# A change to a kernel

A Trainium2 kernel in raw Bass. Each change is traced through the code before it is run; then its result is given, and at the end why.

## The inputs

From the reference program:

~~~python
D_MODEL = 2048
BATCH = 1
SEQ = 256
DEPTH = 2
MIX_WIDTH = D_MODEL
A_HEAD_DIM = 64
A_WIDTH = 3 * D_MODEL // 8
A_Q_HEADS = A_WIDTH // A_HEAD_DIM
A_KV_HEADS = A_Q_HEADS // 3
A_GROUP = A_Q_HEADS // A_KV_HEADS
A_KV_WIDTH = A_KV_HEADS * A_HEAD_DIM
WINDOW = 128
ATTN_BLOCK = 128
ROPE_THETA = 500000.0
ROT_DIM = A_HEAD_DIM // 4
B_WIDTH = D_MODEL // 4
B_CONV_WIDTH = 31
C_HEAD_DIM = 128
C_HEADS = (MIX_WIDTH - A_WIDTH - B_WIDTH) // C_HEAD_DIM
C_WIDTH = C_HEADS * C_HEAD_DIM
C_CONV_WIDTH = 4
CHUNK = 64
EPS = 1e-6
MAX_POS_OFFSET = 4096
COL_SPLITS = (A_WIDTH, A_KV_WIDTH, A_KV_WIDTH, A_WIDTH,
              2 * B_WIDTH, B_WIDTH,
              3 * C_WIDTH, C_HEADS, C_HEADS, C_WIDTH)
IN_COLS = sum(COL_SPLITS)
EXPAND = 2
D_INNER = EXPAND * D_MODEL
PLE_DIM = 256
N_MIXERS = 2
POOL_WINDOWS = (2, 4, 8, 16)
N_POOL_GROUPS = len(POOL_WINDOWS)
POOL_GROUP_DIM = D_INNER // N_POOL_GROUPS
LRU_HEADS = 16
LRU_BLOCK = D_INNER // LRU_HEADS
CONV_WIDTH = 4
def setup_inputs(seed=0):
    out = dict(first_inputs(seed))
    for name, value in second_inputs(seed + 1).items():
        if name != "x":
            out[name + "_2"] = value
    return out
def setup_inputs(seed=0):
    import zlib
    import numpy as np
    out = dict(_drawn_inputs(seed))
    spreads = {}
    factors = {'norm_w': 2.894,
     'q_norm_w': 8.0,
     'k_norm_w': 8.0,
     'sinks': 18.051,
     'b_conv_b': 5.075,
     'b_ln_w': 8.0,
     'b_ln_b': 8.0,
     'b_pw_b': 6.482,
     'c_onorm_w': 5.056,
     'conv_b_2': 26.952,
     'lru_ba_2': 194.001,
     'lru_bx_2': 64.0,
     'g_ple_in_2': 32.84,
     'g_pre_2': 6.934,
     'g_post_2': 8.0,
     'pool_b_2': 8.0,
     'pool_scale_2': 8.0,
     'lru_wa_2': 4.732,
     'g_ple_out_2': 8.0}
    for name, (base, spread) in spreads.items():
        noise = np.random.default_rng([zlib.crc32(name.encode()), seed]).standard_normal(out[name].shape)
        drawn = base * np.exp(spread * noise) if base else spread * noise
        out[name] = __import__('jax').numpy.asarray(drawn.astype(out[name].dtype))
    for name, factor in factors.items():
        out[name] = (out[name] * factor).astype(out[name].dtype)
    return out
~~~

## The kernel

This version passes the check below. Parts that the changes do not touch are left out, as marked.

~~~python
import numpy as np
import concourse.bass as bass
from concourse import mybir
from contextlib import ExitStack
F32 = mybir.dt.float32
F32R = mybir.dt.float32r
I32 = mybir.dt.int32
ALU = mybir.AluOpType
ACT = mybir.ActivationFunctionType
AX = mybir.AxisListType
T = 256
NRAW = 5
# ... lines 13 to 123 left out
def table_order():
    first = ["eps", "norm_w", "ones", "ident", "invf", "b_conv_w", "b_conv_b", "c_conv_w", "c_a_log", "c_dt_bias"]
    return first + [n for n in list(const_columns()) + CHAN + ROW if n not in first]
def column_table():
    at, n = {}, 0
    const = const_columns()
    for name in table_order():
        at[name] = n
        n += const[name].shape[1] if name in const else int(np.prod(SHAPE[name])) // (128 if name in CHAN else 1)
    return at, n
class Signals:
# ... lines 135 to 137 left out
        self.at = {}
        self.bank = {}
# ... lines 140 to 146 left out
    def to(self, name, *key):
        return self.sem[name], self.at[name, key] if self.final else 1
# ... lines 149 to 159 left out
    def wait_ge(self, sem, value):
        if self.seen.get(id(sem), 0) < value:
            self.seen[id(sem)] = value
            self.e.wait_ge(sem, value)
def rest(n):
    for _ in range(n):
# ... lines 166 to 177 left out
    def begin(g, first=False):
# ... lines 179 to 181 left out
def program(nc, wall, tab, pos_d, pT_d, xin, xT_d, gpost_d, gplo_d, xsave, out):
# ... lines 183 to 188 left out
    with ctx:
# ... lines 190 to 215 left out
        PS = ctx.enter_context(nc.psum_tensor("PS", [128, 4096], F32))
        K = Signals(nc, ctx)
        up, to = K.up, K.to
# ... lines 219 to 245 left out
        def sbank(*key):
            i = K.bank.get(key, 0)
            return PS[:, 2048 + 512 * i:2560 + 512 * i]
        ident, ones = tbl("ident"), tbl("ones")
# ... lines 250 to 259 left out
        KB, EG, DS, DI, KD = (sc(o0 + 1536 * k, 1536) for k in range(5))
        SS, VN = CK[:, 0:768], KB[:, 0:768]
        UU, TT_, XX = sc(0, 1536), sc(1536, 1536), sc(3072, 1536)
        TC, UC, XC = TT_[:, 0:768], TT_[:, 768:1536], XX[:, 0:768]
        RV, RW, U2, WT, OC = KB, CV, TT_, XX, DS
# ... lines 265 to 276 left out
        UCS = (Q[:, 15372:16396], Q[:, 20512:21536])
# ... lines 278 to 291 left out
        def six(ap):
            return ap[:, 0:384].rearrange("p (u c) -> p u c", u=6)
# ... lines 294 to 296 left out
        for c, ch in enumerate(chunks):
            count[ch[0], ch[1]] = c
        za_end = {}
        for c, (name, l, k0, nk, c0, n) in enumerate(chunks):
# ... lines 301 to 303 left out
        lru_end = max(c for c, ch in enumerate(chunks) if ch[0] == "w_in_2" and ch[1] == 1)
        pool_end = max(c for c, ch in enumerate(chunks) if ch[0] == "w_in_2" and ch[1] == 0)
# ... lines 306 to 309 left out
        for c, (name, l, k0, nk, c0, n) in enumerate(chunks):
# ... lines 311 to 313 left out
        def sync(e, w):
# ... lines 315 to 317 left out
            for c, (name, l, k0, nk, c0, n) in enumerate(chunks):
                if c == 12:
                    e.dma_start(TB[:, NM:], tab[:, NM:]).then_inc(*up("tab", by=16))
                if c == 8:
                    e.dma_start(TB[:, NH:NM], tab[:, NH:NM]).then_inc(*up("near", by=16))
# ... lines 323 to 338 left out
        def tensor(e, w):
# ... lines 340 to 342 left out
            def mm(o, l, r, start=True, stop=True):
                return e.matmul(o, l, r, start=start, stop=stop, skip_group_check=True)
# ... lines 345 to 364 left out
            class Group:
                def __init__(self, src, ready, ncols, mode, nk):
# ... lines 367 to 369 left out
                    self.bank = [bank(self.g, b) for b in range(4 if mode == "wide" else 2)]
                def feed(self, kts=None, col=0, half=None):
                    c = here["c"]
                    name, l, k0, nk, c0, n = chunks[c]
                    if c in split_no:
                        s = split_no[c] % NSPL
                        hi, lo = (v[:, i, 0:nk * n].rearrange("p (k n) -> p k n", k=nk)
                                  for v, i in ((WH, s), (WL, c % NRAW)))
                        w.wait_ge(*to("lo", c))
# ... lines 379 to 384 left out
                    for kl, kt in enumerate(kts):
# ... lines 386 to 390 left out
                        elif self.mode == "wide":
                            passes = ((lo, x[:, 0]), (hi, x.rearrange("p k t -> p (k t)")))
                        else:
                            passes = ((lo, x[:, 0]), (hi, x[:, 1]), (hi, x[:, 0]))
                        for n_p, (wt, s) in enumerate(passes):
                            first = self.done == 0 and n_p == 0
                            last = self.done == self.nk - 1 and n_p == len(passes) - 1
                            end = kl == nk - 1 and n_p == len(passes) - 1
                            if self.mode == "wide":
                                for j in range(4):
                                    i = mm(self.bank[j][:, 512 - s.shape[1]:512], wt[:, kl, 128 * j:128 * j + 128], s,
                                           start=first, stop=last)
                            elif self.mode == "cm":
                                for j in range(self.ncols // 128):
                                    i = mm(self.bank[j // 2][:, 256 * (j % 2):256 * (j % 2) + 256],
                                           wt[:, kl, col + 128 * j:col + 128 * j + 128], s,
                                           start=first and j % 2 == 0, stop=last)
                            else:
                                for j in range(2):
                                    i = mm(self.bank[j][:, 0:self.ncols], s[:, 128 * j:128 * j + 128],
                                           wt[:, kl, col:col + self.ncols], start=first, stop=last)
# ... lines 412 to 416 left out
                        for _ in range(4 * (kl + 1) // nk - 4 * kl // nk):
# ... lines 418 to 420 left out
                def halves(self, l):
                    c = here["c"]
                    name, _, k0, nk, c0, n = chunks[c]
                    hi, lo = (v[:, i, 0:nk * n].rearrange("p (k n) -> p k n", k=nk)
                              for v, i in ((WH, split_no[c] % NSPL), (WL, c % NRAW)))
                    w.wait_ge(*to("lo", c))
                    for j in range(2):
                        for kl in range(nk):
                            x = self.src(k0 + kl)
                            for n_p, (wt, s) in enumerate(((lo, x[:, 0]), (hi, x[:, 1]), (hi, x[:, 0]))):
                                i = mm(self.bank[j][:, 0:n], s[:, 128 * j:128 * j + 128], wt[:, kl], start=False,
# ... lines 432 to 435 left out
                    for _ in range(4):
# ... lines 437 to 446 left out
            def turn(n, i, *ready):
                w.wait_ge(*to(*ready))
                for k in (4 * i, 4 * i + 2):
                    b = side(("norm", n, k), ("norm_a", n, "xt", k + 1) if n in (1, 2) and i < 3 else
                             ("norm_v", n, "hl", k + 1))
                    for j in range(2):
                        for t in range(2):
                            c = 128 * (k + j)
                            o = e.transpose(b[:, 256 * j + 128 * t:256 * j + 128 * t + 128], X[:, t, c:c + 128], ident)
                    o.then_inc(*up("norm_p", n, k))
            def first_opening():
                g = Group(from_h, lambda kt: [hl_of(0, kt)], 512, "cm", 16)
                b = side(("norm", 0, "rb"), ("norm_a", 0, "rb"))
                for i in range(8):
                    g.feed()
                    w.wait_ge(*to("norm_a", 0, "sq", i))
                    for k in (2 * i, 2 * i + 1):
                        o = mm(b[:, 0:256], ones, SQ0[:, k, :], start=(k == 0), stop=(k == 15))
                o.then_inc(*up("norm_p", 0, "rb"))
            def factors():
                w.wait_ge(*to("near"))
                w.wait_ge(*to("norm_a", 0, "rb"))
                b = side(("norm", 0, "sm"), ("norm_v", 0, "sm"))
                for t in range(2):
                    o = e.transpose(b[:, 128 * t:128 * t + 128], RBT[:, 128 * t:128 * t + 128], ident)
                o.then_inc(*up("norm_p", 0, "sm"))
            def opening(n, *steps, mode="cm"):
                def factors():
# ... lines 475 to 477 left out
                    mm(b[:, 0:256], ones, SM[:, 704:960]).then_inc(*up("norm_p", n, "rb"))
# ... lines 479 to 486 left out
            def decays(l):
# ... lines 488 to 490 left out
                mm(b[:, 0:12], tbl("cum"), gs[:, 12:24])
                mm(b[:, 16:28], ones, gs[:, 12:24], start=False).then_inc(*up("dn_p", l, "gc"))
                for k in range(3):
                    b = side(("dn", l, "eg", k), ("dn_v", l, "di", k), ("dn_a", l, "eg", k))
                    for j in range(4):
                        u = 4 * k + j
                        i = mm(b[:, 128 * j:128 * j + 128], gs[:, 12 + u:13 + u].to_broadcast([128, 128]),
                               tbl("cum"), start=(j == 0))
                    i.then_inc(*up("dn_p", l, "eg", k))
            def delta_net(l):
# ... lines 501 to 503 left out
                for k in range(6):
                    b = side(("dn", l, "ss", k), ("dn_a", l, "ln", k))
                    mm(b, ones, sq[:, 512 * k:512 * k + 512]).then_inc(*up("dn_p", l, "ss", k))
                yield from rest(11)
                for k in range(3):
                    b = side(("dn", l, "bt", k), ("dn_v", l, "kb", k))
                    for j in range(4):
                        u = 4 * k + j
                        i = mm(b[:, 128 * j:128 * j + 128], gs[:, u:u + 1].to_broadcast([128, 128]), ident,
                               start=(j == 0))
                    i.then_inc(*up("dn_p", l, "bt", k))
                yield from rest(8)
                for k in range(3):
                    for which, rhs_ in (("kk", KB), ("kq", CQ)):
                        b = side(("dn", l, which, k), ("dn_v", l, which, k))
                        w.wait_ge(*to("dn_v", l, "kb", 2))
                        for j in range(4):
                            us = slice(128 * (4 * k + j), 128 * (4 * k + j) + 128)
                            i = mm(b[:, 128 * j:128 * j + 128], CK[:, us], rhs_[:, us], start=(j == 0))
                        i.then_inc(*up("dn_p", l, which, k))
                    yield
                yield from rest(2)
                lo, hi = slice(0, 64), slice(64, 128)
# ... lines 527 to 535 stand in the diff
                    for rows, at, near, wide, first in blocks(k):
                        i = mm(b[rows, at], UU[rows, wide], ident[rows, rows], start=first)
                    i.then_inc(*up("dn_p", l, "tu", k))
                yield
                w.wait_ge(*to("dn_a", l, "cs", 3))
                w.wait_ge(*to("dn_a", l, "cs", 4))
                for src, which in ((CV, "tv"), (CK, "tk")):
                    for k in range(3):
                        b = side(("dn", l, which, k), ("dn_v", l, which, k))
                        for j in range(4):
                            us = slice(128 * (4 * k + j), 128 * (4 * k + j) + 128)
                            i = e.transpose(b[:, 128 * j:128 * j + 128], src[:, us], ident)
                        i.then_inc(*up("dn_p", l, which, k))
                    yield from rest(2)
# ... lines 550 to 557 stand in the diff
                    if m == 4:
                        w.wait_ge(*to("dn_a", l, "tu", 1))
                    else:
# ... lines 561 to 580 stand in the diff
                for k in range(2):
                    b = side(("dn", l, "x", 128, k), ("dn_v", l, "x", 128, k))
                    for u in range(6 * k, 6 * k + 6):
                        i = mm(b[hi, 64 * (u % 6):64 * (u % 6) + 64], DS[lo, 128 * u + 64:128 * u + 128],
                               TC[lo, 64 * u:64 * u + 64], start=(u % 6 == 0))
                    i.then_inc(*up("dn_p", l, "x", 128, k))
                upper_of_lower(64)
                yield from rest(2)
                for k in range(2):
                    w.wait_ge(*to("dn_v", l, "x", 128, k))
                    w.wait_ge(*to("dn_a", l, "u", 64, k))
                    b = side(("dn", l, "u", 128, k), ("dn_v", l, "u", 128, k))
                    for u in range(6 * k, 6 * k + 6):
                        i = mm(b[lo, 64 * (u % 6):64 * (u % 6) + 64], XC[hi, 64 * u:64 * u + 64],
                               UU[hi, 128 * u + 64:128 * u + 128], start=(u % 6 == 0))
                    i.then_inc(*up("dn_p", l, "u", 128, k))
                yield from rest(2)
                w.wait_ge(*to("dn_v", l, "u", 128, 1))
                for k in range(3):
                    b = side(("dn", l, "uv", k), ("dn_a", l, "uv", k))
                    for j in range(4):
                        us = slice(128 * (4 * k + j), 128 * (4 * k + j) + 128)
                        i = mm(b[:, 128 * j:128 * j + 128], UU[:, us], RV[:, us], start=(j == 0))
                    i.then_inc(*up("dn_p", l, "uv", k))
                for k in range(2):
                    b = side(("dn", l, "wk", k), ("dn_a", l, "wk", k))
                    for h in range(3 * k, 3 * k + 3):
                        us = slice(256 * h + 128, 256 * h + 256)
                        i = mm(b[:, 128 * (h % 3):128 * (h % 3) + 128], RW[:, us], UU[:, us], start=(h % 3 == 0))
                    i.then_inc(*up("dn_p", l, "wk", k))
                yield from rest(2)
                def of(t, h):
                    return slice(256 * h + 128 * t, 256 * h + 128 * t + 128)
                w.wait_ge(*to("dn_a", l, "uv", 2))
                for k in range(2):
                    b = side(("dn", l, "kv", k), ("dn_a", l, "s", k))
                    for h in range(3 * k, 3 * k + 3):
                        i = mm(b[:, 128 * (h % 3):128 * (h % 3) + 128], KD[:, of(0, h)], U2[:, of(0, h)],
                               start=(h % 3 == 0))
                    i.then_inc(*up("dn_p", l, "kv", k))
                for k in range(2):
                    b = side(("dn", l, "o", 0, k), ("dn_a", l, "o", 0, k))
                    for h in range(3 * k, 3 * k + 3):
                        i = mm(b[:, 128 * (h % 3):128 * (h % 3) + 128], U2[:, of(0, h)], DI[:, of(0, h)],
# ... lines 625 to 628 left out
                for k in range(2):
                    b = side(("dn", l, "ws", k), ("dn_v", l, "vn", k))
                    for h in range(3 * k, 3 * k + 3):
                        i = mm(b[:, 128 * (h % 3):128 * (h % 3) + 128], WT[:, of(1, h)], SS[:, 128 * h:128 * h + 128],
# ... lines 633 to 636 left out
                for k in range(2):
                    b = side(("dn", l, "o", 1, k), ("dn_a", l, "o", 1, k))
                    for h in range(3 * k, 3 * k + 3):
                        o = b[:, 128 * (h % 3):128 * (h % 3) + 128]
                        hs = slice(128 * h, 128 * h + 128)
                        mm(o, SS[:, hs], CQ[:, of(1, h)], start=(h % 3 == 0), stop=False)
                        i = mm(o, VN[:, hs], DI[:, of(1, h)], start=False)
# ... lines 644 to 646 left out
                for k in range(3):
                    b = side(("dn", l, "on", k), ("dn_a", l, "on", k))
                    mm(b, ones, DI[:, 512 * k:512 * k + 512]).then_inc(*up("dn_p", l, "on", k))
            def conformer(l):
# ... lines 651 to 653 left out
                for m in range(4):
                    i = mm(b[:, 0:256], ones, ACC[:, m, :], start=(m == 0), stop=(m == 3))
# ... lines 656 to 659 left out
                for m in range(4):
                    i = mm(b[:, 0:256], ones, CFT[:, 256 * m:256 * m + 256], start=(m == 0), stop=(m == 3))
                i.then_inc(*up("cf_p", l, "var"))
                yield
            def attention(l):
# ... lines 665 to 670 left out
                for k in range(5):
                    b = side(("at", l, "qt", k), ("at_a", l, "qt", k))
                    for j in range(2):
                        n = 2 * k + j
                        for t in range(2):
                            src = q4[:, t, 2 * n:2 * n + 2, :].rearrange("p a d -> p (a d)") if n < 6 else \
                                kr[:, t, n - 6, :, :].rearrange("p r d -> p (r d)")
                            i = e.transpose(b[:, 256 * j + 128 * t:256 * j + 128 * t + 128], src, ident)
                    i.then_inc(*up("at_p", l, "qt", k))
                yield from rest(3)
                def scores(q):
                    w.wait_ge(*to("at_a", l, "qt", 4))
                    for h in range(4 * q, 4 * q + 4):
                        b = side(("at", l, "s", h), ("at_v", l, "s", h))
                        b0 = 64 * (h % 2)
                        mm(b[:, 0:128], qt[b0:b0 + 64, h // 2, 0:128], kt2[b0:b0 + 64, h // 3, 0:128])
                        mm(b[:, 128:384], qt[b0:b0 + 64, h // 2, 128:256], kt2[b0:b0 + 64, h // 3, 0:256],
                           start=False).then_inc(*up("at_p", l, "s", h))
                def turned(q):
                    w.wait_ge(*to("at_v", l, "p", q))
                    for n in range(3 * q, 3 * q + 3):
                        b = side(("at", l, "turn", n), ("at_a" if n % 2 else "at_v", l, "turn", n))
                        for j in range(4):
                            u = 4 * n + j
                            i = e.transpose(b[:, 128 * j:128 * j + 128], AP_[:, 128 * u:128 * u + 128], ident)
                        i.then_inc(*up("at_p", l, "turn", n))
# ... lines 697 to 700 left out
                turned(0)
# ... lines 702 to 704 left out
                turned(1)
                yield from rest(8)
                turned(2)
# ... lines 708 to 712 left out
                for n in range(3):
                    b = side(("at", l, "av", n), ("at_v", l, "av", n))
                    for j in range(2):
                        for q in range(2):
                            h = 4 * n + 2 * j + q
                            o = b[64 * q:64 * q + 64, 256 * j:256 * j + 256]
                            vs = slice(64 * (h // 3), 64 * (h // 3) + 64)
                            mm(o[:, 0:128], av[:, 0, vs], s3[:, h, 0:128], start=(j == 0))
                            mm(o[:, 128:256], av[:, 0, vs], s3[:, h, 128:256], start=False, stop=False)
                            i = mm(o[:, 128:256], av[:, 1, vs], s3[:, h, 256:384], start=False)
                    i.then_inc(*up("at_p", l, "av", n))
                yield
            def block1(l):
# ... lines 726 to 734 left out
                dc = begin(decays(l), first=True)
                for _ in range(3):
                    proj(l, 512)
                finish(dc)
                dn = begin(delta_net(l), first=True)
# ... lines 740 to 755 left out
                for g in (ga, gb):
                    for _ in range(3):
# ... lines 758 to 785 left out
            def pool_layer():
                assert here["g"] + 1 == POOL_G[0]
                def load_u(g):
                    if g:
                        proj(2, 512, "wide")
                    else:
                        opening(2, (3, "ev_v", 39))
                    proj(2, 512, "wide")
                load_u(0)
                for g in range(4):
                    proj(2, 512, "wide")
                    proj(2, 512, "wide")
                    if g > 0:
                        out_part(0, g - 1)
                    for i in range(2):
                        Group(lambda kt: D[:, kt], lambda kt: [("d_v", g, kt // 4)], 512, "wide",
# ... lines 802 to 805 left out
            def lru_layer():
                def gates(n):
# ... lines 808 to 814 left out
                    for k0 in (0, 4):
                        wt = W[:, c % NRAW, :].rearrange("p (k n) -> p k n", k=8)[:, k0:k0 + 4, :]
                        for kl in range(2):
                            for h in range(2):
                                for j in range(2):
                                    i = mm(bank(g, k0 // 2 + h)[:, 256 * j:256 * j + 256],
# ... lines 821 to 827 left out
                    for _ in range(4):
# ... lines 829 to 833 left out
                for n in range(8):
                    if n < 7:
                        proj(4, 512, "wide")
                        proj(4, 512, "wide")
# ... lines 838 to 842 left out
                proj(4, 512, "wide")
                out_part(1, 3, halves=2)
            def post(l, n):
# ... lines 846 to 854 left out
                for _ in range(3):
# ... lines 856 to 864 left out
        def scalar(e, w):
# ... lines 866 to 876 left out
            def high(c):
# ... lines 878 to 883 left out
                e.activation(WH[:, s % NSPL, 0:m], W[:, c % NRAW, 0:m], ACT.Copy).then_inc(*up("hi", c))
# ... lines 885 to 921 left out
            def turned(n, k, dst, *name):
                w.wait_ge(*to("norm_p", n, k))
                for j in range(2):
                    act(dst[:, k + j, :], sbank("norm", n, k)[:, 256 * j:256 * j + 256], ACT.Copy,
                        "norm_a", n, *name, k + j, scale=TB[:, gain[n] + k + j:gain[n] + k + j + 1], lag=j)
# ... lines 927 to 976 left out
            def decays(l, g4):
# ... lines 978 to 988 left out
                for k in range(3):
                    cs = slice(512 * k, 512 * k + 512)
# ... lines 991 to 1082 left out
            def attention(l):
# ... lines 1084 to 1108 left out
                def turned(q):
                    for n in range(3 * q, 3 * q + 3):
                        if n % 2:
                            w.wait_ge(*to("at_p", l, "turn", n))
                            act(AS[:, 512 * n:512 * n + 512], sbank("at", l, "turn", n), ACT.Copy,
                                "at_a", l, "turn", n)
# ... lines 1115 to 1231 left out
            def load_gain(l, i):
                cs = slice(512 * i, 512 * i + 512)
                e.dma_start(GP[:, cs], gpost_d[l:l + 1, cs].to_broadcast([128, 512])).then_inc(
# ... lines 1235 to 1391 left out
            def post(l, n):
# ... lines 1393 to 1418 left out
                def sigmoid(i, t, gi):
                    cs = slice(512 * i, 512 * i + 512)
                    act(O[:, t, cs], bank(gi, t), ACT.Sigmoid, *(("ev_a", gi) if t else ("post_a", "sg", l, i)),
# ... lines 1422 to 1451 left out
        def vector(e, w):
# ... lines 1453 to 1463 left out
            def tt(o, a, b, op, *sig, lag=0):
                before(lag)
                e.tensor_tensor(o, a, b, op).then_inc(*after(sig))
# ... lines 1467 to 1487 left out
            def low(c):
# ... lines 1489 to 1491 left out
                w.wait_ge(*to("hi", c))
                e.tensor_tensor(WL[:, c % NRAW, 0:m], W[:, c % NRAW, 0:m], WH[:, s % NSPL, 0:m].bitcast(F32),
                                ALU.subtract).then_inc(*up("lo", c))
            def tick(again=False):
# ... lines 1496 to 1498 left out
                for _ in range(4):
                    pump()
            def group(n):
                for _ in range(n):
# ... lines 1503 to 1506 left out
            def total(sid):
# ... lines 1508 to 1510 left out
                reduce(SM[:, 8:10], SM[:, 0:8].rearrange("p (t g) -> p t g", t=2), ALU.add, "norm_v", "sum", sid)
            gain = {0: AT["norm_w"], 1: AT["norm_w"] + 16, 2: AT["g_pre_2"], 3: AT["g_ple_in_2"],
                    4: AT["g_pre_2"] + 16, 5: AT["g_ple_in_2"] + 16}
            def lower(n, i):
                for k in range(4 * i, 4 * i + 4):
                    w.wait_ge(*to("norm_a", n, "hh", k | 1))
                    stt(HL[:, k, :], sbank("norm", n, k - k % 2)[:, 256 * (k % 2):256 * (k % 2) + 256],
# ... lines 1518 to 1542 left out
            def first_opening():
# ... lines 1544 to 1546 left out
                for _ in range(3):
# ... lines 1548 to 1552 left out
            def opening(n, sid):
# ... lines 1554 to 1561 left out
                for t in range(2):
                    ts(DIAG[:, t, :], ident, SM[:, 10 + t:11 + t], None, ALU.mult, None,
                       *(("norm_v", n, "diag") if t else ()), lag=t)
                for _ in range(1 if n == 4 else 2):
                    tick()
                w.wait_ge(*to("norm_p", n, "rb"))
                copy(RBT[:, :], sbank("norm", n, "rb")[:, 0:256], "norm_v", n, "rb")
# ... lines 1569 to 1575 left out
            def summed(dst, g):
                w.wait_ge(*to("ev_a", g))
                for b in range(2):
                    tt(dst(b), dst(b), sums(g, b, 1), ALU.add, lag=b)
                for b in range(2):
                    tt(dst(b), dst(b), rb(2), ALU.mult, *(("ev_v", g) if b else ()), lag=1)
            def rope_tables():
                posf, ang, kk = SM[:, 12:14], SM[:, 16:32], SM[:, 32:48]
                w.wait_ge(*to("near"))
# ... lines 1585 to 1592 left out
                for shift, add, dst in ((0.0, 0.0, ROPE[:, 0:16]), (0.25, float(np.float32(np.pi / 2)), ROPE[:, 16:32])):
                    ts(kk, ang, float(1 / (2 * np.pi)), shift, ALU.mult, ALU.add)
                    ts(kk, kk, MAGIC, None, ALU.add, None)
                    ts(kk, kk, -MAGIC, None, ALU.add, None)
                    stt(dst, kk, -C1, ang, ALU.mult, ALU.add)
                    stt(dst, kk, -C2, dst, ALU.mult, ALU.add)
                    stt(dst, kk, -C3, dst, ALU.mult, ALU.add)
                    ts(dst, dst, add, lim, ALU.add, ALU.min)
                    ts(dst, dst, -lim, None, ALU.max, None, *(("norm_v", "rope") if shift else ()))
            def softplus(o, x, s, n, *ready):
                e_, z, q = s[:, 0:n], s[:, n:2 * n], s[:, 2 * n:3 * n]
                w.wait_ge(*to(*ready))
                ts(z, e_, 2.0, None, ALU.add, None)
# ... lines 1606 to 1610 left out
                for k in (15, 13, 11, 9, 7, 5, 3):
                    stt(e_, e_, 1.0 / k, q, ALU.add, ALU.mult)
                yield
                stt(e_, e_, 1.0, z, ALU.add, ALU.mult)
                ts(e_, e_, 2.0, None, ALU.mult, None)
                stt(o, x, 0.0, e_, ALU.max, ALU.add)
            def taps(l, i, n):
# ... lines 1618 to 1620 left out
                for k in range(3):
                    for m in range(n):
                        wk = TB[:, wo + 18 * k + 4 * i + m:wo + 18 * k + 4 * i + m + 1]
                        end = ("dn_v", l, "tap", i) if k == 2 and m == n - 1 else ()
                        stt(CT[:, 4 * i + m, :], RAW[:, 4 * i + m, k:k + 256], wk, CT[:, 4 * i + m, :], ALU.mult,
                            ALU.add, *end, lag=n - 1 if k else m)
                        yield
            bt, gcs, gls, kdw = gs[:, 0:12], gs[:, 36:48], gs[:, 48:60], gs[:, 72:84]
            def decays(l):
                w.wait_ge(*to("dn_a", l, "th"))
                ts(bt, gs[:, 84:96], 0.5, 0.5, ALU.mult, ALU.add, "dn_v", l, "beta")
                w.wait_ge(*to("tab"))
                a3 = gs[:, 132:144].rearrange("p (h t) -> p h t", h=6)
                tt(a3, a3, row("c_dt_bias", l).unsqueeze(2).to_broadcast([128, 6, 2]), ALU.add, "dn_v", l, "adt")
# ... lines 1635 to 1640 left out
                copy(pair(gs[:, 36:60]), pair(sbank("dn", l, "gc")[:, 0:32])[:, :, 0:12], "dn_v", l, "gc")
                tt(kdw, gls, gcs, ALU.subtract, "dn_v", l, "kdw")
                for k in range(3):
                    w.wait_ge(*to("dn_p", l, "eg", k))
                    for j in range(4):
                        u = 4 * k + j
                        ts(DI[:, 128 * u:128 * u + 128], sbank("dn", l, "eg", k)[:, 128 * j:128 * j + 128],
# ... lines 1648 to 1651 left out
            def delta_net(l):
# ... lines 1653 to 1660 left out
                tt(u12(DS), u12(DI), tbl("strict").unsqueeze(1).to_broadcast([128, 12, 128]), ALU.mult)
# ... lines 1662 to 1664 left out
                for k in range(3):
                    cs = slice(512 * k, 512 * k + 512)
                    w.wait_ge(*to("dn_p", l, "bt", k))
                    tt(KB[:, cs], CK[:, cs], sbank("dn", l, "bt", k), ALU.mult, "dn_v", l, "kb", k, lag=k)
                yield from rest(4)
                for k in range(3):
                    cs = slice(512 * k, 512 * k + 512)
                    w.wait_ge(*to("dn_p", l, "kk", k))
                    tt(DS[:, cs], sbank("dn", l, "kk", k), DS[:, cs], ALU.mult, "dn_v", l, "kk", k)
                    w.wait_ge(*to("dn_p", l, "kq", k))
                    tt(DI[:, cs], sbank("dn", l, "kq", k), DI[:, cs], ALU.mult, "dn_v", l, "kq", k, lag=1)
                    tt(quad(UU[:, cs]), quad(DS[:, cs]), tbl("lv2").unsqueeze(1).to_broadcast([128, 4, 128]), ALU.mult,
                       lag=1)
                    tt(quad(UU[:, cs]), quad(UU[:, cs]), ident.unsqueeze(1).to_broadcast([128, 4, 128]), ALU.add,
# ... lines 1679 to 1684 left out
                    return v[:, 4 * k:4 * k + 4].unsqueeze(2).to_broadcast([128, 4, 128])
                for k in range(3):
                    cs = slice(512 * k, 512 * k + 512)
                    w.wait_ge(*to("dn_p", l, "tv", k))
                    tt(quad(RV[:, cs]), quad(sbank("dn", l, "tv", k)), per(bt, k), ALU.mult, "dn_v", l, "tv", k, lag=k)
                yield from rest(2)
                w.wait_ge(*to("dn_a", l, "kdw"))
                for k in range(3):
                    cs = slice(512 * k, 512 * k + 512)
                    w.wait_ge(*to("dn_p", l, "tk", k))
                    for t, dst, v, sig in ((1, RW, gs[:, 60:72], ()), (0, KD, kdw, ("dn_v", l, "tk", k))):
                        tt(heads(dst)[:, 2 * k:2 * k + 2, t, :], quad(sbank("dn", l, "tk", k))[:, t::2, :],
                           v.rearrange("p (h t) -> p h t", t=2)[:, 2 * k:2 * k + 2, t].unsqueeze(2).to_broadcast(
                               [128, 2, 128]), ALU.mult, *sig, lag=2 * k + 1 - t)
                yield from rest(2)
                for m in LEVELS[:-1]:
                    for k in range(2):
                        w.wait_ge(*to("dn_p", l, "x", m, k))
                        tt(six(XC[:, 384 * k:384 * k + 384]), six(sbank("dn", l, "x", m, k)),
                           tbl(f"lv{m}", 64).unsqueeze(1).to_broadcast([128, 6, 64]), ALU.mult, "dn_v", l, "x", m, k,
# ... lines 1705 to 1714 stand in the diff
                    copy(XC[64:128, 384 * k:384 * k + 384], sbank("dn", l, "x", 128, k)[64:128, 0:384],
                         "dn_v", l, "x", 128, k, lag=k)
                yield from rest(2)
                for k in range(2):
                    w.wait_ge(*to("dn_p", l, "u", 128, k))
                    copy(corner(UU, 0, 1)[:, 6 * k:6 * k + 6, :], six(sbank("dn", l, "u", 128, k)[0:64, :]),
                         "dn_v", l, "u", 128, k, lag=k)
                yield from rest(2)
                yield from rest(6)
                w.wait_ge(*to("dn_a", l, "uv", 2))
                for k in range(2):
                    w.wait_ge(*to("dn_p", l, "ws", k))
                    tt(three(VN[:, 384 * k:384 * k + 384]), heads(U2)[:, 3 * k:3 * k + 3, 1, :],
                       three(sbank("dn", l, "ws", k)), ALU.subtract, "dn_v", l, "vn", k, lag=k)
                yield from rest(9)
                w.wait_ge(*to("dn_a", l, "onr"))
                stt(OC, OC, TB[:, AT["c_onorm_w"] + l:AT["c_onorm_w"] + l + 1], KD, ALU.mult, ALU.mult)
                yc = Y[:, 10:16, :].rearrange("p i c -> p (i c)")
                w.wait_ge(*to("dn_a", l, "zc", 1))
                tt(yc, yc, OC, ALU.mult, "dn_v", l, "y")
            def conformer(l):
# ... lines 1736 to 1739 left out
                ts(yb, yb, 0.5, 0.5, ALU.mult, ALU.add)
# ... lines 1741 to 1743 left out
                for k in range(30):
                    for m in range(4):
                        wk = TB[:, wo + 4 * k + m:wo + 4 * k + m + 1]
                        end = ("cf_v", l, "taps") if k == 29 and m == 3 else ()
                        stt(ACC[:, m, :], HB[:, m, k:k + 256], wk, ACC[:, m, :], ALU.mult, ALU.add, *end,
# ... lines 1749 to 1754 left out
                stt(ACC, sbank("cf", l, "mu")[:, 0:256].unsqueeze(1).to_broadcast([128, 4, 256]), -1.0 / 512, ACC,
                    ALU.mult, ALU.add, "cf_v", l, "mu")
# ... lines 1757 to 1760 left out
            def attention(l):
                qk3 = QK.rearrange("p (n d) -> p n d", d=64)
                w.wait_ge(*to("at_a", l, "sq"))
                reduce(sm[:, 0:32], SQ.rearrange("p (n d) -> p n d", d=64), ALU.add, "at_v", l, "ss")
# ... lines 1765 to 1785 left out
                tt(x2, r4[2], r4[3], ALU.add, lag=1)
# ... lines 1787 to 1795 left out
                def scores(q):
                    hs = slice(4 * q, 4 * q + 4)
                    for h in range(4 * q, 4 * q + 4):
                        w.wait_ge(*to("at_p", l, "s", h))
                        stt(s3[:, h, :], sbank("at", l, "s", h)[:, 0:384], 0.125, tbl("amask", 384), ALU.mult, ALU.add,
                            "at_v", l, "s", h, lag=h % 4)
                    for b_, (c0, c1) in enumerate(parts):
# ... lines 1803 to 1807 left out
                def weights(q):
                    hs = slice(4 * q, 4 * q + 4)
                    w.wait_ge(*to("at_a", l, "es", q))
                    tt(den[:, :, hs], den[:, :, hs], es[:, :, hs], ALU.add)
                    recip(den[:, :, hs], den[:, :, hs])
                    for b_, (c0, c1) in enumerate(parts):
# ... lines 1814 to 1816 left out
                def turned(q):
                    for n in range(3 * q, 3 * q + 3):
                        if n % 2 == 0:
                            w.wait_ge(*to("at_p", l, "turn", n))
                            copy(AS[:, 512 * n:512 * n + 512], sbank("at", l, "turn", n), "at_v", l, "turn", n,
                                 lag=1 if n > 3 * q + 1 else 0)
# ... lines 1823 to 1827 left out
                turned(0)
# ... lines 1829 to 1832 left out
                turned(1)
# ... lines 1834 to 1836 left out
                turned(2)
                yield from rest(4)
                for n in range(3):
# ... lines 1840 to 1842 left out
                    tt(ya, ya, sbank("at", l, "av", n), ALU.mult, "at_v", l, "av", n, lag=n)
                yield
            def block1(l):
# ... lines 1846 to 1852 left out
                if not l:
                    w.wait_ge(*to("norm_p", 0, "sm"))
                    copy(SM[:, 10:12], sbank("norm", 0, "sm")[:, 0:256:128], "norm_v", 0, "sm")
# ... lines 1856 to 1863 left out
                dc = begin(decays(l), first=True)
                for i in range(5):
# ... lines 1866 to 1868 left out
                    if i == 2:
                        finish(dc)
                        dn = begin(delta_net(l), first=True)
# ... lines 1872 to 1886 left out
                for m in range(4):
                    stt(Y[:, 6 + m, :], bank(g, m // 2)[:, 256 * (m % 2):256 * (m % 2) + 256],
                        tb("b_pw_b", 4 * l + m), Y[:, 6 + m, :], ALU.add, ALU.mult, *(("ev_v", g) if m == 3 else ()),
# ... lines 1890 to 1895 left out
                def add_x(i, g):
                    w.wait_ge(*to("back", l))
                    for t in range(2):
                        v = X[:, t, 512 * i:512 * i + 512]
                        tt(v, v, bank(g, t), ALU.add, *(("ev_v", g) if t else ()), lag=t)
# ... lines 1901 to 1903 left out
                for _ in range(6):
# ... lines 1905 to 1914 left out
            def out_part(l, g, halves=1):
                for hf in range(halves):
                    if halves == 2 and hf:
                        finish(here["last"])
                    for i in range(4):
                        gi = group(2 // halves)
                        cs = slice(512 * i, 512 * i + 512)
                        if g:
                            for t in range(2):
                                tt(O[:, t, cs], O[:, t, cs], bank(gi, t), ALU.add, *(("ev_v", gi) if t else ()), lag=t)
                        if g == 3 and hf == halves - 1:
                            w.wait_ge(*to("norm_a", "ss", 3 + 4 * l, i, 1))
                            w.wait_ge(*to(f"gpost{i}", l))
                            for t in range(2):
                                tt(O[:, t, cs], O[:, t, cs], GP[:, cs], ALU.mult, lag=1)
            def pool_layer():
                def windows(g, i):
                    src, k = PU, 1
                    for s in range(g + 1):
                        dst = (PA, PB)[s % 2]
                        tt(dst[:, :, 16:272], src[:, :, 16:272], src[:, :, 16 - k:272 - k], ALU.add)
# ... lines 1936 to 1970 left out
                for g in range(4):
# ... lines 1972 to 1977 left out
                    for i in range(2):
                        gi = group(2)
                        finish(here["z"])
                        for j in range(4):
                            n = 4 * i + j
                            w.wait_ge(*to("ev_a", gi))
                            stt(MIX[:, j, :], bank(gi, j)[:, 256:512], tb("pool_b_2", 8 * g + n), MIX[:, j, :],
                                ALU.add, ALU.add, lag=j)
# ... lines 1986 to 1992 left out
            def lru_layer():
                wo = AT["conv_w_2"]
                def conv(n):
# ... lines 1996 to 1998 left out
                    for k in range(3):
                        yield from rest(4)
                        for m in range(4):
                            i = 4 * n + m
                            wk = TB[:, wo + 32 * k + i:wo + 32 * k + i + 1]
                            stt(ucv[:, m, :], RAWL[:, m, k:k + 256], wk, ucv[:, m, :], ALU.mult, ALU.add,
                                *(("uc_v", n) if k == 2 and m == 3 else ()), lag=3 if k else m)
                def chain(n, gi):
# ... lines 2007 to 2010 left out
                    UC = UCS[n % 2]
# ... lines 2012 to 2026 left out
                    for k, c_ in enumerate(cut):
                        w.wait_ge(*to("step_a", "rt", n, k))
                        tt(IG[:, c_], IG[:, c_], TA[:, c_], ALU.mult)
                        for j in range(m * k, m * (k + 1)):
                            js = slice(256 * j, 256 * j + 256)
                            before(j - m * k)
                            e.tensor_tensor_scan(TA[:, js], R[:, js], IG[:, js], 0.0, ALU.mult, ALU.add).then_inc(
# ... lines 2034 to 2075 left out
            def post(l, n):
                total(3 + 4 * l)
                w.wait_ge(*to("norm_a", "rstd", 3 + 4 * l))
                for i in range(4):
                    cs = slice(512 * i, 512 * i + 512)
# ... lines 2081 to 2116 left out
                for i in range(4):
                    cs = slice(512 * i, 512 * i + 512)
# ... lines 2119 to 2133 left out
        for f, _ in engines:
# ... lines 2135 to 2138 left out
        def _(e):
            sync(e, Waits(e))
        @block.tensor
        def _(e):
            tensor(e, Waits(e))
        @block.vector
        def _(e):
            vector(e, Waits(e))
        @block.scalar
        def _(e):
# ... lines 2149 to 2191 left out
~~~

## The check

Each version is built for the chip and then run in the instruction-level simulator with its race detector on. The run must end, and the outputs must be finite and agree with the reference within bounds. A version can fail by a data race, a semaphore race, a deadlock, NaN or inf, wrong values, a read of memory that it has not written, or a refusal by the build. The simulator fills memory that was never written with NaN and refuses most reads of bytes that still belong to an earlier tile. The race detector takes semaphore waits and drains, with what follows from them, as order. Queue order serves between TensorE's matmuls and transposes, except in the row-tile case below; on another engine it does not order a compute instruction's write after an earlier compute instruction's read, whatever the distance. It also counts as data races, when nothing orders them, two engines on one PSUM bank and 32-partition quadrant, reads included; two matmuls from different row tiles of one tiling mode into one bank and quadrant; and two Pool instructions in which different Q7 cores both read or both write the same 16 partitions, the cores being counted from each operand's start partition. A wait on an engine's compute instruction covers its earlier compute instructions. Most reads of SBUF or PSUM bytes last written under another tensor's name are refused, padding included.

## Change 1, to the kernel above

~~~diff
--- before.py
+++ after.py
@@ -527,9 +527,12 @@
                 def blocks(k):
                     for u in range(6 * k, 6 * k + 6):
                         for r, rows in enumerate((lo, hi)):
-                            here_ = slice(64 * (u % 6), 64 * (u % 6) + 64)
+                            at = slice(64 * (u % 6), 64 * (u % 6) + 64)
                             near, wide = slice(64 * u, 64 * u + 64), slice(128 * u + 64 * r, 128 * u + 64 * r + 64)
-                            yield rows, here_, near, wide, u % 6 == 0
+                            yield rows, at, near, wide, u % 6 == 0
+                def by_head(r, u):
+                    c = 384 * r + 64 * (u // 2)
+                    return (lo, hi)[u % 2], slice(c, c + 64)
                 for k in range(2):
                     b = side(("dn", l, "tu", k), ("dn_a", l, "tu", k))
                     w.wait_ge(*to("dn_v", l, "uu", 1 + k))
@@ -550,8 +553,14 @@
                 def upper_of_lower(m):
                     for k in range(2):
                         b = side(("dn", l, "tr", m, k), ("dn_a", l, "u", m, k))
-                        for rows, at, near, wide, first in blocks(k):
-                            i = mm(b[rows, at], TC[rows, near], ident[rows, rows], start=first)
+                        if m == 64:
+                            for rows, at, near, wide, first in blocks(k):
+                                i = mm(b[rows, at], TC[rows, near], ident[rows, rows], start=first)
+                        else:
+                            rows = (lo, hi)[k]
+                            for q in range(6):
+                                i = e.transpose(b[:, 64 * q:64 * q + 64], TC[rows, 128 * q:128 * q + 128],
+                                                ident[rows, rows])
                         i.then_inc(*up("dn_p", l, "tr", m, k))
                 for m in LEVELS[:-1]:
                     w.wait_ge(*to("dn_v", l, "kk", 2))
@@ -561,20 +570,33 @@
                         w.wait_ge(*to("dn_v", l, "t", m // 2, 1))
                     for k in range(2):
                         b = side(("dn", l, "x", m, k), ("dn_v", l, "x", m, k))
-                        for rows, at, near, wide, first in blocks(k):
-                            i = mm(b[rows, at], DS[rows, wide], TC[rows, near], start=first)
+                        if m == 4:
+                            for rows, at, near, wide, first in blocks(k):
+                                i = mm(b[rows, at], DS[rows, wide], TC[rows, near], start=first)
+                        else:
+                            rows = (lo, hi)[k]
+                            for u in range(12):
+                                at = slice(64 * (u // 2), 64 * (u // 2) + 64)
+                                i = mm(b[(lo, hi)[u % 2], at], DS[rows, 128 * u + 64 * k:128 * u + 64 * k + 64],
+                                       TC[rows, 64 * u:64 * u + 64], start=(u < 2))
                         i.then_inc(*up("dn_p", l, "x", m, k))
                     if m > 4:
                         upper_of_lower(m // 2)
                     yield from rest(2)
                     for k in range(2):
-                        w.wait_ge(*to("dn_v", l, "x", m, k))
+                        w.wait_ge(*to("dn_v", l, "x", m, 1 if m > 4 else k))
                         if m > 4:
-                            w.wait_ge(*to("dn_a", l, "u", m // 2, k))
+                            w.wait_ge(*to("dn_a", l, "u", m // 2, 1))
                         b = side(("dn", l, "t", m, k), ("dn_v", l, "t", m, k))
-                        for rows, at, near, wide, first in blocks(k):
-                            i = mm(b[rows, at], UC[rows, near] if m > 4 else UU[rows, wide], XC[rows, near],
-                                   start=first)
+                        if m == 4:
+                            for rows, at, near, wide, first in blocks(k):
+                                i = mm(b[rows, at], UU[rows, wide], XC[rows, near], start=first)
+                        else:
+                            for q in range(6):
+                                for r in range(2):
+                                    rows, there = by_head(r, 2 * q + k)
+                                    i = mm(b[64 * r:64 * r + 64, 64 * q:64 * q + 64], UC[rows, there],
+                                           XC[rows, there], start=(q == 0))
                         i.then_inc(*up("dn_p", l, "t", m, k))
                     yield from rest(2)
                 w.wait_ge(*to("dn_v", l, "t", 64, 1))
@@ -1705,10 +1727,12 @@
                            lag=k)
                     yield from rest(2)
                     for k in range(2):
-                        cs = slice(384 * k, 384 * k + 384)
+                        if m > 4:
+                            v = TC.rearrange("p (q two c) -> p q two c", q=6, two=2)[:, :, k, :]
+                        else:
+                            v = six(TC[:, 384 * k:384 * k + 384])
                         w.wait_ge(*to("dn_p", l, "t", m, k))
-                        tt(TC[:, cs], TC[:, cs], sbank("dn", l, "t", m, k)[:, 0:384], ALU.add, "dn_v", l, "t", m, k,
-                           lag=k)
+                        tt(v, v, six(sbank("dn", l, "t", m, k)), ALU.add, "dn_v", l, "t", m, k, lag=k)
                     yield from rest(2)
                 for k in range(2):
                     w.wait_ge(*to("dn_p", l, "x", 128, k))
~~~

### Trace

1. The diff by hunk.
 - 527: renames `here_` to `at` in `blocks`; adds `by_head(r, u)`, returning rows (lo, hi)[u%2] and columns 384r+64(u//2).
 - 550: `upper_of_lower(m)` for m≠64 becomes six [64,128] transposes per bank; key "tr" and its release are unchanged.
 - 561: "x" for m>4 puts one row half k in each bank, for 12 units; the waits before "t" become index 1; "t" for m>4 uses `by_head`.
 - 1705: the DVE update of TC takes units of parity k for m>4, and a 3-D view for m=4.

2. Names. `at`, `near` and `wide` remain what `blocks` yields, and its callers unpack five values. `lo, hi` are set before `by_head`. No printed line after the diff uses `here_`. In `upper_of_lower` the new `rows` is local to that function.

3. "x" at m=8, k=0: `mm(b[(lo, hi)[u % 2], at], DS[rows, 128*u + 64*k:...], TC[rows, 64*u:...])`.
 - u=0: DS[0:64, 0:64], TC[0:64, 0:64], out rows 0-63, columns 0-63.
 - u=1: DS[0:64, 128:192], TC[0:64, 64:128], out rows 64-127, columns 0-63.
 - u=7: out rows 64-127, columns 192-255.
 - u=11: DS columns 1408-1471, TC 704-767, out rows 64-127, columns 320-383.
 - With k=1 the rows are 64-127 and DS columns 128u+64 to 128u+127, which is the old `wide` for r=1.
 
 So the products are those of the old code, and all 128×384 of each bank are written.

4. Do the start flags lose data? `start=(u < 2)`: u=0 clears quadrants 0 and 1, u=1 clears quadrants 2 and 3 and leaves the first two alone. By the Trainium skill's PSUM page a `first_mm` clears the bank only over the quadrants written, and a later matmul without it overwrites where the bit is clear. Units 2 to 11 take fresh columns, so they overwrite. Nothing stale is added.

5. Does a row-tile conflict arise? In the old code lo rows went to lo partitions and hi rows to hi. Now a bank receives both partition halves, but every matmul in bank k=0 has K on partitions 0-63, and every one in bank k=1 on 64-127. One bank therefore sees one row tile; the two column tiles are on disjoint quadrants. The second k takes another `side` bank. Reuse of a bank goes through the release named in `side`, a DVE or ACT read that comes after the writes. In "x" for m>4 no pair of row tiles shares a live bank.

6. XC. DVE writes `six(XC[:, 384k:384k+384])` from `six(sbank("dn", l, "x", m, k))`, times the 64-wide `lv{m}`. After it, XC rows of u%2, columns 384r+64(u//2), hold X for block r of unit u, with k acting as r. `by_head(r, u)` gives exactly that place: r=1, u=7 gives rows hi, columns 384+192=576 to 639. The mask now meets a block by u%2 instead of r. Could its two row halves differ? Its table's construction is in lines left out; a level up to 64 has the same pattern inside each 64-wide diagonal block, so a mask dependent on the half would have no use in the method. Nothing printed points to a difference.

7. "tr" for m=4, 8, 16, 32: `e.transpose(b[:, 64q:64q+64], TC[rows, 128q:128q+128], ident[rows, rows])`. The input is [64,128], the identity [64,64] on the same partitions, the output [128,64]: `in.T @ identity` has just these shapes. Output rows 0-63 are unit 2q transposed, rows 64-127 unit 2q+1. q=5 reads TC columns 640-767 and writes 320-383. Is the transpose legal? Element size matches the passing fp32 transposes with `ident` into PS as far as TC is an fp32 scratch view. Operand starts 0 and 64 are row tiles, output start 0 with 128 columns. If each transpose clears has_written bits, the data of earlier q stay, and nothing accumulates later.

8. UC. The ACT copy for "u" stands in left-out lines. The old reader used UC[rows, 64u], with bank k holding unit u at columns 64(u%6) on the same rows; that fixes the copy as UC[:, 384k:384k+384] from bank columns 0-383. With the new bank content, UC at `by_head(r, u)` is the transpose of TC's block r of unit u. For m=64 the old `blocks` layout is kept, so the copy to UU and level 128 see what they saw.

9. "t" at m=8, k=1, q=0: `by_head(0, 1)` gives rows hi, columns 0-63, into b[0:64, 0:64]; r=1 gives hi, 384-447, into b[64:128, 0:64]. q=5: r=1 gives columns 704-767, out columns 320-383. Row half equals k throughout, one row tile per bank; `start=(q == 0)` clears once for each half, on distinct quadrants. UC and XC sit on the same partitions, as the contraction needs. The value is T·X for block r of unit 2q+k.

10. DVE update: `TC.rearrange("p (q two c) -> p q two c", q=6, two=2)[:, :, k, :]` has c=64 and selects unit 2q+k on all rows, shape [128,6,64]. `six(sbank(...))` has the same shape and row halves are r. This agrees with step 9. For m=4 the view is the old 384 columns. TC is back in its old layout after each level, as "x" at 128 (`TC[lo, 64*u:...]`) requires. Only one input is in PSUM.

11. Does k=1, with `lag=k`, race k=0 on DVE? The two now interleave over TC in 64-column pieces instead of occupying halves. Units 2q and 2q+1 share no byte: 128q to 128q+63 against 128q+64 to 128q+127. Thus no order between them is needed. The k=0 call keeps lag 0.

12. RAW on PE. "t" k=0 now reads XC from both "x" copies (r=0 and r=1) and both UC halves. `w.wait_ge(*to("dn_v", l, "x", m, 1 if m > 4 else k))` and `("dn_a", l, "u", m // 2, 1)` wait for the later of each pair; a wait on an engine's compute instruction covers its earlier compute instructions. "x" k=0 reads units of both parities and follows the wait on `("dn_v", l, "t", m // 2, 1)`. The transposes come after the same wait. At m=4, `tu` 1 is still waited for.

13. WAR. DVE writes parity k of TC after `dn_p t m k`, a PE instruction later than all of that level's "x" and "tr" readers. The skill's TensorE page says matmuls complete in program order. XC is overwritten after the next level's "x" signal, later than the "t" readers; UC likewise after the next "tr".

14. Could the stronger waits lock? DVE emits "x" 0 and 1 without a yield between them, needing only PE signals issued before. Both "tr" signals precede "t" 0. The four slots are x0, x1, tr0, tr1, and "t" 0 needs releases already due. The old PE code waited for the same index-1 signals before "t" 1, with only "t" 0 in between. DVE's wait for "t" 0 comes after its "x" 1, so no cycle closes.

15. Weighing. No fault was found. The riskiest new access is "t" k=0 reading XC and UC from both halves, closed by the index-1 waits; the left-out UC copy and mask table, and the builder's handling of a 64-row transpose, are the remaining doubts. The version is expected to pass.

Verdict before the run: it passes the check (chance of passing: 88 in 100).

### Result

The version passed the check.

## Why change 1 passed

A near version failed with a data race:

~~~text
PsumBankConflict: PSUM bank conflict (core 0): PE WRITE(PS) and the earlier PE WRITE(PS) both use PSUM bank 5, partitions 0-31, and nothing orders them: the earlier instruction is PE instruction #1983 and engine PE is only synchronized with PE instructions through #1958. PSUM collision: two Tensor Engine matmuls from different row tiles (stationary operands at SBUF partitions 0 and 64, tiling mode 64x64) write the same PSUM bank quadrant (partitions 0-63 and 0-63) without ordering. The PE array runs different row tiles of one tiling mode concurrently; on trn2 this is NRT error 1004 (PSUM_COLLISION) at 4 or more fp32 columns per matmul and silently wrong sums at 1-2 columns.
[cut]
~~~

From that version to this one (the hunks that bear on the fault; one other is left out):

~~~diff
--- before.py
+++ after.py
@@ -531,9 +531,7 @@
                             near, wide = slice(64 * u, 64 * u + 64), slice(128 * u + 64 * r, 128 * u + 64 * r + 64)
                             yield rows, at, near, wide, u % 6 == 0
-                def turned(k):
-                    for u in range(6 * k, 6 * k + 6):
-                        for r in range(2):
-                            c = 64 * (2 * (u // 2) + r)
-                            yield (lo, hi)[u % 2], slice(c - 384 * k, c - 384 * k + 64), slice(c, c + 64)
+                def by_head(r, u):
+                    c = 384 * r + 64 * (u // 2)
+                    return (lo, hi)[u % 2], slice(c, c + 64)
                 for k in range(2):
                     b = side(("dn", l, "tu", k), ("dn_a", l, "tu", k))
@@ -560,8 +558,8 @@
                                 i = mm(b[rows, at], TC[rows, near], ident[rows, rows], start=first)
                         else:
-                            for q in range(3 * k, 3 * k + 3):
-                                for r, rows in enumerate((lo, hi)):
-                                    c = 128 * (q - 3 * k) + 64 * r
-                                    i = e.transpose(b[:, c:c + 64], TC[rows, 128 * q:128 * q + 128], ident[rows, rows])
+                            rows = (lo, hi)[k]
+                            for q in range(6):
+                                i = e.transpose(b[:, 64 * q:64 * q + 64], TC[rows, 128 * q:128 * q + 128],
+                                                ident[rows, rows])
                         i.then_inc(*up("dn_p", l, "tr", m, k))
                 for m in LEVELS[:-1]:
@@ -573,8 +571,13 @@
                     for k in range(2):
                         b = side(("dn", l, "x", m, k), ("dn_v", l, "x", m, k))
-                        for (rows, at, near, wide, first), (to_, there, _) in zip(blocks(k), turned(k)):
-                            if m == 4:
-                                to_, there = rows, at
-                            i = mm(b[to_, there], DS[rows, wide], TC[rows, near], start=first)
+                        if m == 4:
+                            for rows, at, near, wide, first in blocks(k):
+                                i = mm(b[rows, at], DS[rows, wide], TC[rows, near], start=first)
+                        else:
+                            rows = (lo, hi)[k]
+                            for u in range(12):
+                                at = slice(64 * (u // 2), 64 * (u // 2) + 64)
+                                i = mm(b[(lo, hi)[u % 2], at], DS[rows, 128 * u + 64 * k:128 * u + 64 * k + 64],
+                                       TC[rows, 64 * u:64 * u + 64], start=(u < 2))
                         i.then_inc(*up("dn_p", l, "x", m, k))
                     if m > 4:
@@ -582,13 +585,17 @@
                     yield from rest(2)
                     for k in range(2):
-                        w.wait_ge(*to("dn_v", l, "x", m, k))
+                        w.wait_ge(*to("dn_v", l, "x", m, 1 if m > 4 else k))
                         if m > 4:
-                            w.wait_ge(*to("dn_a", l, "u", m // 2, k))
+                            w.wait_ge(*to("dn_a", l, "u", m // 2, 1))
                         b = side(("dn", l, "t", m, k), ("dn_v", l, "t", m, k))
-                        for (rows, at, near, wide, first), (from_, _, there) in zip(blocks(k), turned(k)):
-                            if m == 4:
+                        if m == 4:
+                            for rows, at, near, wide, first in blocks(k):
                                 i = mm(b[rows, at], UU[rows, wide], XC[rows, near], start=first)
-                            else:
-                                i = mm(b[rows, at], UC[from_, there], XC[from_, there], start=first)
+                        else:
+                            for q in range(6):
+                                for r in range(2):
+                                    rows, there = by_head(r, 2 * q + k)
+                                    i = mm(b[64 * r:64 * r + 64, 64 * q:64 * q + 64], UC[rows, there],
+                                           XC[rows, there], start=(q == 0))
                         i.then_inc(*up("dn_p", l, "t", m, k))
                     yield from rest(2)
~~~

The new layout could most easily have broken by putting two row tiles into one PSUM bank quadrant. Any version that turns the 64×64 blocks this way sends products from rows 0-63 and from rows 64-127 to the same output half.

The near version did that. In "x", `b[to_, there]` took its half from `(lo, hi)[u % 2]` while the operand's `rows` alternated with r. For u=0, stationary operands at partitions 0 and 64 both wrote partitions 0-63 of one bank. Its "t" mixed them too: u=0 and u=1 both reached the lo half for r=0, from lo and hi rows. The message's mode 64x64, with stationary starts 0 and 64, fits either; "x" comes first and is the likely pair. Its transposes also mixed row halves in one bank, a conflict that the printed message does not report.

Here `rows = (lo, hi)[k]` fixes one row tile per bank in "x" and "tr", and `by_head(r, 2 * q + k)` does so in "t". For m=4, and in `upper_of_lower(64)`, `b[rows, at]` keeps different row tiles on different quadrants, as the passing kernel did.

The rule comes from the message, and the Trainium skill's PSUM page supports it for the chip: TensorE queue order does not protect different row tiles of one tiling mode writing one bank and quadrant.

The trace in hindsight. The forecast was right. Steps 5 and 9 decided it: one row tile for each bank in "x" and in "t". Step 12 closed the other new risk, the reads of both XC and UC halves, by the index-1 waits.



Step 6 (the mask not depending on the row half) and step 8 (the ACT copy to UC) rested on left-out lines. Step 14's "The four slots are x0, x1, tr0, tr1" was a guess about slot assignment. The pass settles the first two as far as the check goes, along with the doubt of steps 7 and 15 whether the builder takes a [64,128] transpose; of step 14 it shows only that nothing locked, not which slots were used.

To carry over. When a change sends matmul results to another partition half than their operands' rows, list for each PSUM bank and quadrant the start partitions of the stationary operands; two different row tiles of one tiling mode there need ordering that queue order does not give.
